# A change to a kernel

A Trainium2 kernel in Tile. Each change is traced through the code before it is run; then its result is given, and at the end why.

## The inputs

From the reference program:

~~~python
D_MODEL = 1024
BATCH = 1
SEQ = 512
DEPTH = 1
MLA_HEADS = 16
MLA_Q_RANK = 256
MLA_KV_RANK = 256
MLA_NOPE_DIM = 64
MLA_ROPE_DIM = 32
MLA_QK_DIM = MLA_NOPE_DIM + MLA_ROPE_DIM
MLA_V_DIM = D_MODEL // MLA_HEADS
ROPE_THETA = 10000.0
DIFF_HEADS = 8
DIFF_QK_DIM = 64
DIFF_V_DIM = D_MODEL // DIFF_HEADS
N_EXPERTS = 16
CAPACITY_FACTOR = 2
EXPERT_FF = 2 * D_MODEL
Q_BLOCK = 128
EPS = 1e-6
IN_COLS = (
    MLA_Q_RANK,
    MLA_KV_RANK,
    MLA_ROPE_DIM,
    DIFF_HEADS * 2 * DIFF_QK_DIM,
    DIFF_HEADS * 2 * DIFF_QK_DIM,
    DIFF_HEADS * DIFF_V_DIM,
    D_MODEL,
    D_MODEL,
)
IN_WIDTH = sum(IN_COLS)
kernel_name = "hybrid_mla_diffattn_ec_moe_block"
_drawn_inputs = setup_inputs
def setup_inputs(seed: int = 0) -> dict:
    key = jax.random.key(seed)
    ks = jax.random.split(key, 24)
    f32 = jnp.float32
    def normal(k, shape, fan_in):
        return jax.random.normal(k, shape, f32) * (fan_in ** -0.5)
    def gain(k, shape):
        return 1.0 + 0.02 * jax.random.normal(k, shape, f32)
    x = jax.random.normal(ks[0], (BATCH, SEQ, D_MODEL), f32)
    offsets = jax.random.randint(ks[1], (BATCH, 1), 0, 1024, dtype=jnp.int32)
    positions = offsets + jnp.arange(SEQ, dtype=jnp.int32)[None, :]
    return {
        "x": x,
        "positions": positions,
        "attn_norm_w": gain(ks[2], (DEPTH, D_MODEL)),
        "w_in": normal(ks[3], (DEPTH, D_MODEL, IN_WIDTH), D_MODEL),
        "b_gate": 0.02 * jax.random.normal(ks[4], (DEPTH, 2 * D_MODEL), f32),
        "mla_q_norm_w": gain(ks[5], (DEPTH, MLA_Q_RANK)),
        "mla_w_uq": normal(ks[6], (DEPTH, MLA_Q_RANK, MLA_HEADS * MLA_QK_DIM), MLA_Q_RANK),
        "mla_kv_norm_w": gain(ks[7], (DEPTH, MLA_KV_RANK)),
        "mla_w_ukv": normal(ks[8], (DEPTH, MLA_KV_RANK, MLA_HEADS * (MLA_NOPE_DIM + MLA_V_DIM)), MLA_KV_RANK),
        "mla_q_hnorm_w": gain(ks[9], (DEPTH, MLA_QK_DIM)),
        "mla_k_hnorm_w": gain(ks[10], (DEPTH, MLA_QK_DIM)),
        "diff_q_hnorm_w": gain(ks[11], (DEPTH, DIFF_QK_DIM)),
        "diff_k_hnorm_w": gain(ks[12], (DEPTH, DIFF_QK_DIM)),
        "diff_lambda": 0.1 * jax.random.normal(ks[13], (DEPTH, 4, DIFF_QK_DIM), f32),
        "diff_subln_w": gain(ks[14], (DEPTH, DIFF_V_DIM)),
        "w_out": normal(ks[15], (DEPTH, D_MODEL, D_MODEL), D_MODEL),
        "ffn_norm_w": gain(ks[16], (DEPTH, D_MODEL)),
        "router_w": normal(ks[17], (DEPTH, D_MODEL, N_EXPERTS), D_MODEL),
        "expert_w_gate": normal(ks[18], (DEPTH, N_EXPERTS, D_MODEL, EXPERT_FF), D_MODEL),
        "expert_w_up": normal(ks[19], (DEPTH, N_EXPERTS, D_MODEL, EXPERT_FF), D_MODEL),
        "expert_w_down": normal(ks[20], (DEPTH, N_EXPERTS, EXPERT_FF, D_MODEL), EXPERT_FF),
    }
def setup_inputs(seed=0):
    import zlib
    import numpy as np
    out = dict(_drawn_inputs(seed))
    spreads = {}
    factors = {'attn_norm_w': 2.892,
     'b_gate': 8.0,
     'mla_q_norm_w': 8.0,
     'mla_kv_norm_w': 8.0,
     'mla_q_hnorm_w': 8.0,
     'mla_k_hnorm_w': 8.0,
     'diff_q_hnorm_w': 4.532,
     'diff_k_hnorm_w': 4.82,
     'diff_lambda': 4.62,
     'diff_subln_w': 12.005,
     'ffn_norm_w': 3.39}
    for name, (base, spread) in spreads.items():
        noise = np.random.default_rng([zlib.crc32(name.encode()), seed]).standard_normal(out[name].shape)
        drawn = base * np.exp(spread * noise) if base else spread * noise
        out[name] = __import__('jax').numpy.asarray(drawn.astype(out[name].dtype))
    for name, factor in factors.items():
        out[name] = (out[name] * factor).astype(out[name].dtype)
    return out
~~~

## The kernel

This version passes the check below. Parts that the changes do not touch are left out, as marked.

~~~python
from itertools import chain
import numpy as np
import concourse.bacc as bacc
import concourse.bass as bass
import concourse.tile as tile
from concourse import mybir
from concourse.bass_utils import run_bass_kernel_spmd
from concourse.masks import make_identity
F32 = mybir.dt.float32
F32R = mybir.dt.float32r
I32 = mybir.dt.int32
BF16 = mybir.dt.bfloat16
AF = mybir.ActivationFunctionType
OP = mybir.AluOpType
AX = mybir.AxisListType
PSUM = bass.MemoryType.PSUM
DRAM = bass.MemoryType.DRAM
T, D, NT, KT = 512, 1024, 4, 8
EPS = 1e-6
BIG = 3.0e38
SC_MLA = 96.0 ** -0.5
PI = 3.1415925
INV_FREQ = np.float32(10000.0) ** (np.arange(0, 32, 2, dtype=np.float32) / np.float32(32))
INV_FREQ = (np.float32(1) / INV_FREQ).astype(np.float32)
NE, CAP, FF = 16, 64, 2048
ORDER = "eeeemmaxaaaahhhhbbbbbc"
NRE, NRA, NRB = (ORDER.count(c) for c in "eab")
NPR = NE // 2
def split_const(x, parts, bits=11):
    out = []
    for _ in range(parts):
        m, e = np.frexp(x)
        p = float(np.ldexp(np.trunc(np.ldexp(m, bits)), int(e) - bits))
        out.append(p)
        x = x - p
    return out
def build(tc, A, out):
    nc = tc.nc
    V, S, G, PE, SY = nc.vector, nc.scalar, nc.gpsimd, nc.tensor, nc.sync
# ... lines 40 to 42 left out
    w_ukv = A["mla_w_ukv"][0].rearrange("(k p) c -> p k c", p=128)
    w_out = A["w_out"][0].rearrange("(k p) c -> p k c", p=128)
    out2 = out[0]
    def rsqrt(pool, v, tag):
        p, n = v.shape
        yi = pool.tile([p, n], I32, name=tag + "_y", tag=tag + "_y", bufs=2)
        V.tensor_scalar(yi, v.bitcast(I32), -0.5, float(0x5F3759DF), op0=OP.mult, op1=OP.add)
        y = yi.bitcast(F32)
        a = pool.tile([p, n], F32, name=tag + "_a", tag="rs_a", bufs=2)
        for _ in range(3):
            V.scalar_tensor_tensor(a, v, -0.5, y, OP.mult, OP.mult)
            V.tensor_mul(a, a, y)
            V.scalar_tensor_tensor(y, a, 1.5, y, OP.add, OP.mult)
        return y
    def rsqrt1(pool, w, tag, V=V):
        yi = pool.tile([w.shape[0], 1], I32, name=tag + "_y", tag=tag + "_y", bufs=2)
        V.tensor_scalar(yi, w.bitcast(I32), -0.5, float(0x5F3759DF - 0x40400000), op0=OP.mult, op1=OP.add)
        y = yi.bitcast(F32)
        a = pool.tile([w.shape[0], 1], F32, name=tag + "_a", tag="rs_a", bufs=2)
        for _ in range(3):
            V.tensor_scalar(a, y, w, y, op0=OP.mult, op1=OP.mult)
            V.tensor_scalar(y, a, 1.5, y, op0=OP.add, op1=OP.mult)
        return y
    def split_evac(hi, lo, ps, col):
        S.activation(hi, ps, AF.Copy, scale=col)
        V.scalar_tensor_tensor(lo, ps, col, hi.bitcast(F32), OP.mult, OP.subtract)
    from contextlib import ExitStack
    with ExitStack() as es:
        cst = es.enter_context(tc.tile_pool(name="cst", bufs=1))
        dram = es.enter_context(tc.tile_pool(name="scratch", bufs=1, space=DRAM))
        gBd = dram.tile([D, T], F32, name="gBd")
        distd = dram.tile([128, NT * T], F32, name="distd")
        mpool = es.enter_context(tc.tile_pool(name="mrg", bufs=1))
        att, prj = ExitStack(), ExitStack()
        ps = att.enter_context(tc.tile_pool(name="ps", bufs=1, space=PSUM, reuse_waits="tile"))
        hpool = prj.enter_context(tc.tile_pool(name="hT", bufs=1, reuse_waits="tile"))
        wpool = prj.enter_context(tc.tile_pool(name="w", bufs=1, reuse_waits="tile"))
        def ps_tile(tag, name, shape=(128, 512)):
            bufs = {"s": 3, "tr": 2, "pv": 1, "pj": 2}[tag]
            return ps.tile(list(shape), F32, name=name, tag=tag, bufs=bufs)
        p0 = tc.tile_pool(name="p0", bufs=1, side="right")
        p0p = p0.__enter__()
        xt, wcr = [], []
        anw = p0p.tile([1, D], F32, name="anw")
        S.dma_start(anw, A["attn_norm_w"])
        for t in range(NT):
            xx = p0p.tile([128, D], F32, name=f"x{t}", tag="x", bufs=NT)
            SY.dma_start(xx, x_in[t * 128:(t + 1) * 128])
            xt.append(xx)
            ww = p0p.tile([128, 2, 544], F32, name=f"wc{t}", tag="wcr", bufs=4)
            SY.dma_start(ww, w_in[:, 2 * t:2 * t + 2, 0:544])
            wcr.append(ww)
        def w_raw(shape):
            return wpool.tile(list(shape), F32, name="wr", tag="wr", bufs=2)
        def w_split(src, shape, eng=None, raw=None, q=SY):
            r = raw
            if r is None:
                r = w_raw(shape)
                q.dma_start(r, src)
            hl = wpool.tile([shape[0], 2] + list(shape[1:]), F32R, name="hl", tag="hl", bufs=5)
            S.activation(hl[:, 0], r, AF.Copy)
            (eng or V).tensor_tensor(hl[:, 1], r, hl[:, 0].bitcast(F32), OP.subtract)
            return hl
        ident = cst.tile([128, 128], F32, name="ident")
        make_identity(nc, ident)
        vr = p0p.tile([48, 128], F32, name="vr")
# ... lines 109 to 118 left out
        one1 = p0p.tile([1, 128], F32, name="one1")
# ... lines 120 to 125 left out
        hTh = hpool.tile([128, KT, T], F32R, name="hTh", tag="hh")
        hTl = hpool.tile([128, KT, T], F32R, name="hTl", tag="hl")
        ssx = cst.tile([128, NT], F32, name="ssx")
        wc = []
        for t in range(NT):
            j = p0p.tile([128, D], F32, name="junk", tag="junk", bufs=2)
# ... lines 132 to 135 left out
            vx = cst.tile([128, 1], F32, name="vx", tag="vx", bufs=2)
# ... lines 137 to 149 left out
        vT = cst.tile([128, 48], F32, name="vT")
# ... lines 151 to 153 left out
        AN, BG, QN, KVN, SUB, FN, MQ, MK, DQ, DK = 0, 8, 24, 26, 28, 29, 37, 38, 39, 40
# ... lines 155 to 159 left out
        V.tensor_scalar(vT[:, BG:BG + 16], vT[:, BG:BG + 16], 0.5, None, op0=OP.mult)
        def col(j, n=128, lo=0):
            return vT[lo:n, j:j + 1]
        p0.__exit__(None, None, None)
        def proj3(p, sta, mov, first=True, last=True):
            n = len(sta)
            for k in range(n):
                (sh, sl), (mh, ml) = sta[k], mov[k]
                PE.matmul(p, sh, mh, start=first and k == 0, stop=False)
                PE.matmul(p, sh, ml, start=False, stop=False)
                PE.matmul(p, sl, mh, start=False, stop=last and k == n - 1)
        def h_sta(k, t):
            return hTh[:, k, t * 128:(t + 1) * 128], hTl[:, k, t * 128:(t + 1) * 128]
        pa1 = tc.tile_pool(name="lat", bufs=1, side="right", reuse_waits="tile")
        pa1p = pa1.__enter__()
        pa2 = tc.tile_pool(name="qkv", bufs=1, side="right", reuse_waits="tile")
        pa2p = pa2.__enter__()
        pa = tc.tile_pool(name="mla", bufs=1, side="right", reuse_waits="tile")
        pap = pa.__enter__()
        posi = cst.tile([128, NT], I32, name="posi")
        G.dma_start(posi, A["positions"][0].rearrange("(t p) -> p t", p=128))
        pi_h = cst.tile([128, NT], I32, name="pi_h")
        pi_l = cst.tile([128, NT], I32, name="pi_l")
        V.tensor_scalar(pi_h, posi, 12, None, op0=OP.arith_shift_right)
        V.tensor_scalar(pi_l, posi, 4095, None, op0=OP.bitwise_and)
        pf_h = cst.tile([128, NT], F32, name="pf_h")
        pf_l = cst.tile([128, NT], F32, name="pf_l")
        V.tensor_copy(pf_h, pi_h)
        V.tensor_copy(pf_l, pi_l)
        posf = cst.tile([128, NT], F32, name="posf")
        V.scalar_tensor_tensor(posf, pf_h, 4096.0, pf_l, OP.mult, OP.add)
        hw = pa1p.tile([128, 2, 32], F32, name="hw")
        for j, n in enumerate(("mla_q_hnorm_w", "mla_k_hnorm_w")):
            G.dma_start(hw[:, j], bass.AP(tensor=A[n].tensor, offset=A[n].offset + 64, ap=[[0, 128], [1, 32]]))
        frq = pa1p.tile([128, 16], F32, name="frq")
        for i in range(16):
            G.memset(frq[:, i:i + 1], float(INV_FREQ[i]))
        def small(name, shape, dt=F32):
            return pap.tile(list(shape), dt, name=name, tag="tb", bufs=7)
# ... lines 199 to 218 left out
        for cmp, sgn in ((OP.is_gt, -1.0), (OP.is_lt, 1.0)):
            V.tensor_scalar(w_m, r, -sgn * float(np.pi), None, op0=cmp)
            for c in c2pi[:3]:
                V.scalar_tensor_tensor(r, w_m, sgn * c, r, OP.mult, OP.add)
        cs = small("cs", [128, NT, 2, 16])
        V.tensor_copy(cs[:, :, 1], r)
        hp_ = split_const(np.pi / 2, 3)
        V.tensor_scalar(w_m, r, float(np.pi / 2), None, op0=OP.is_gt)
        V.tensor_scalar(r, r, hp_[0], None, op0=OP.add)
        for c in c2pi[:2]:
            V.scalar_tensor_tensor(r, w_m, -c, r, OP.mult, OP.add)
        V.tensor_scalar(r, r, hp_[1], hp_[2], op0=OP.add, op1=OP.add)
        V.scalar_tensor_tensor(cs[:, :, 0], w_m, -float(np.float32(2 * np.pi - c2pi[0] - c2pi[1])), r, OP.mult, OP.add)
        V.tensor_scalar(cs, cs, PI, -PI, op0=OP.min, op1=OP.max)
        csv = pa1p.tile([128, NT, 2, 16], F32, name="csv")
        S.activation(csv, cs, AF.Sin)
        CC, SS = [], []
        for j in range(2):
            cc = pa1p.tile([128, NT, 2, 16], F32, name=f"cc{j}")
            ss = pa1p.tile([128, NT, 2, 16], F32, name=f"ss{j}")
# ... lines 239 to 247 left out
        zc = pap.tile([128, NT, 512], F32, name="zc", tag="pt", bufs=2)
        kr = pa1p.tile([128, NT, 32], F32, name="kr")
        ssc = cst.tile([128, 3, NT], F32, name="ssc")
        for t in range(NT):
            for a, (c0, c1) in enumerate(((0, 256), (256, 544))):
                p = ps_tile("pj", "zcp")[:, :c1 - c0]
                proj3(p, [h_sta(k, t) for k in range(KT)],
                      [(wc[k // 2][:, 0, k % 2, c0:c1], wc[k // 2][:, 1, k % 2, c0:c1]) for k in range(KT)])
                j = pap.tile([128, 256], F32, name="junk", tag="sq", bufs=2)
                S.activation(j, p[:, :256], AF.Square, accum_out=ssc[:, a, t:t + 1])
# ... lines 258 to 262 left out
        vc = cst.tile([128, 2 * NT], F32, name="vc")
# ... lines 264 to 269 left out
        cTh = pa1p.tile([128, 4, T], F32R, name="cTh")
        cTl = pa1p.tile([128, 4, T], F32R, name="cTl")
        for a in range(4):
# ... lines 273 to 275 left out
            split_evac(cTh[:, a], cTl[:, a], p, col(QN + a))
        def rope(dst, src, cc, ss, tmp, eng):
            eng.tensor_tensor(tmp[:, :, 0], src[:, :, 1], ss[:, :, 0], OP.mult)
            eng.tensor_tensor(tmp[:, :, 1], src[:, :, 0], ss[:, :, 1], OP.mult)
            eng.tensor_tensor(dst, src, cc, OP.mult)
            eng.tensor_tensor(dst, dst, tmp, OP.add)
        krr = pa1p.tile([128, NT, 32], F32, name="krr")
        ktm = pa1p.tile([128, NT, 32], F32, name="ktm")
        rope(krr.rearrange("p t (a i) -> p t a i", a=2), kr.rearrange("p t (a i) -> p t a i", a=2),
             CC[1], SS[1], ktm.rearrange("p t (a i) -> p t a i", a=2), V)
        mrgs = [mpool.tile([128, KT // 2, T], F32, name="mrg", tag="m8", bufs=2) for _ in range(2)]
        def mrg(c):
            return mrgs[c // 4][:, c % 4]
        def gate_tile(dst, c0, bias_j):
            hl = w_split(w_in[:, :, c0:c0 + 128], (128, KT, 128))
            p = ps_tile("pj", "gate")
            proj3(p, [(hl[:, 0, k], hl[:, 1, k]) for k in range(KT)],
                  [(hTh[:, k], hTl[:, k]) for k in range(KT)])
            S.activation(dst, p, AF.Tanh, bias=col(BG + bias_j), scale=0.5)
        dst0 = pap.tile([128, NT, T], F32, name="dst0", tag="pt", bufs=2)
        prow = pap.tile([128, T], I32, name="prow", tag="pr", bufs=4)
        G.dma_start(prow, bass.AP(tensor=A["positions"].tensor, offset=A["positions"].offset, ap=[[0, 128], [1, T]]))
        ti = pap.tile([128, T], I32, name="ti", tag="pr", bufs=4)
        V.tensor_scalar(ti, prow, 12, None, op0=OP.arith_shift_right)
        V.tensor_scalar(prow, prow, 4095, None, op0=OP.bitwise_and)
        tl = pap.tile([128, T], F32, name="tl", tag="pr", bufs=4)
        V.tensor_copy(tl, prow)
        th = pap.tile([128, T], F32, name="th", tag="pr", bufs=4)
        V.tensor_copy(th, ti)
        for t in range(NT):
            V.tensor_scalar(dst0[:, t], th, pf_h[:, t:t + 1], 4096.0, op0=OP.subtract, op1=OP.mult)
            V.scalar_tensor_tensor(dst0[:, t], tl, pf_l[:, t:t + 1], dst0[:, t], OP.subtract, OP.add)
            V.scalar_tensor_tensor(dst0[:, t], dst0[:, t], -1.0, dst0[:, t], OP.mult, OP.max)
        SY.dma_start(distd[:, :], dst0.rearrange("p t k -> p (t k)"))
        lm = pap.tile([128, 4, 64], F32, name="lm", tag="sq", bufs=2)
        G.dma_start(lm, bass.AP(tensor=A["diff_lambda"].tensor, offset=A["diff_lambda"].offset,
                                ap=[[0, 128], [64, 4], [1, 64]]))
        lj = pap.tile([128, 64], F32, name="lj", tag="tb", bufs=7)
        ls = cst.tile([128, 2], F32, name="ls")
# ... lines 315 to 318 left out
        nlam = cst.tile([128, 1], F32, name="nlam")
        V.tensor_tensor(nlam, ls[:, 1:2], ls[:, 0:1], OP.subtract)
        V.tensor_scalar(nlam, nlam, -(0.8 - 0.6 * 1.0), None, op0=OP.add)
        def mla_group(g):
            uq = w_split(w_uq[:, :, g * 384:(g + 1) * 384], (128, 2, 384))
            ukv = w_split(w_ukv[:, :, g * 512:(g + 1) * 512], (128, 2, 512))
            q = pa2p.tile([128, NT, 4, 96], F32, name="q", tag="q", bufs=2)
            kv = pa2p.tile([128, NT, 4, 64], F32, name="kv", tag="kv", bufs=2)
            kn = pa2p.tile([128, NT, 4, 96], F32, name="kn", tag="kn", bufs=2)
            ss = pap.tile([128, 2, NT, 4], F32, name="ss", tag="ss", bufs=2)
            for t in range(NT):
# ... lines 330 to 332 left out
                sq = pap.tile([128, 384], F32, name="sq", tag="sq", bufs=2)
# ... lines 334 to 339 left out
                sq = pap.tile([128, 384], F32, name="sq", tag="sq", bufs=2)
# ... lines 341 to 346 left out
            vq = pap.tile([128, 32], F32, name="vq", tag="vq", bufs=2)
            V.tensor_scalar(vq, ss.rearrange("p a t h -> p (a t h)"), 1.0 / 96, EPS, op0=OP.mult, op1=OP.add)
            rq = rsqrt(pap, vq, "rq")
            eng = V if g == 0 else G
            q16 = q.rearrange("p t h d -> p (t h) d")
            k16 = kn.rearrange("p t h d -> p (t h) d")
# ... lines 353 to 355 left out
            tmp = pap.tile([128, NT, 4, 32], F32, name="tmp", tag="tmp", bufs=1)
# ... lines 357 to 365 left out
        def mla_head(g, i, q, kn, kv):
            qT = pap.tile([96, 2, T], F32R, name="qT", tag="qT", bufs=2)
            kT = pap.tile([96, 2, T], F32R, name="kT", tag="kT", bufs=2)
# ... lines 369 to 373 left out
            PT = pap.tile([128, NT, T], F32, name="PT", tag="pt", bufs=2)
            for t in range(NT):
# ... lines 376 to 378 left out
                st = pap.tile([128, 3], F32, name="st", tag="st", bufs=6)
                V.tensor_reduce(st[:, 0:1], p, AX.X, OP.max, negate=True)
                pr = pap.tile([128, T], F32, name="pr", tag="pr", bufs=4)
# ... lines 382 to 398 left out
        for g in range(4):
            if g < 3:
                grp[g + 1] = None
            for pair in range(2):
# ... lines 403 to 413 left out
                gs = pap.tile([128, T], F32, name="gs", tag="pr", bufs=4)
# ... lines 415 to 421 left out
        xpool = es.enter_context(tc.tile_pool(name="xm", bufs=1, side="right", reuse_waits="tile"))
        pb3 = ExitStack()
        pbhp = pb3.enter_context(tc.tile_pool(name="dst", bufs=1, side="right", reuse_waits="tile"))
        pbnp = pb3.enter_context(tc.tile_pool(name="dbn", bufs=1, side="right", reuse_waits="tile"))
        pb1p = pb3.enter_context(tc.tile_pool(name="dqk", bufs=1, side="right", reuse_waits="tile"))
        pb = tc.tile_pool(name="dif", bufs=1, side="right", reuse_waits="tile")
        pbp = pb.__enter__()
        def diff_proj(h):
            wq = []
            for i in range(4):
# ... lines 432 to 436 left out
                hl = wpool.tile([128, 2, 2, 384], F32R, name="hl", tag="hl", bufs=5)
# ... lines 438 to 441 left out
            qkv = pbp.tile([128, NT, 384], F32, name="qkv", tag="qkv", bufs=3)
            ss = pbp.tile([128, NT, 4], F32, name="ss", tag="ss", bufs=2)
            for t in range(NT):
# ... lines 445 to 447 left out
                sq = pbnp.tile([128, 256], F32, name="sq", tag="sq", bufs=2)
# ... lines 449 to 452 left out
            vq = pbp.tile([128, 16], F32, name="vq", tag="vq", bufs=2)
            V.tensor_scalar(vq, ss.rearrange("p t a -> p (t a)"), 1.0 / 64, EPS, op0=OP.mult, op1=OP.add)
            rq = rsqrt(pbp, vq, "rq")
            qk2 = pb1p.tile([128, NT, 4, 64], F32, name="qk2", tag="qk2", bufs=2)
# ... lines 457 to 460 left out
            gB = pbp.tile([128, T], F32, name="gB", tag="gB", bufs=2)
# ... lines 462 to 465 left out
        def diff_head(h, qkv, qk2, gB):
# ... lines 467 to 470 left out
            KH = [pbhp.tile([128, T], F32R, name="KH", tag="KH", bufs=2) for _ in range(2)]
# ... lines 472 to 474 left out
            QS = [pbhp.tile([128, T], F32R, name="QS", tag="QS", bufs=2) for _ in range(2)]
# ... lines 476 to 485 left out
            o = pbp.tile([128, NT, 128], F32, name="o", tag="o", bufs=2)
            oss = pbp.tile([128, NT], F32, name="oss", tag="oss", bufs=2)
            for t in range(NT):
                sl = slice(t * 128, (t + 1) * 128)
                bias = pbnp.tile([128, T], F32, name="bias", tag="bias", bufs=2)
                G.tensor_scalar(bias, dist[:, t], slope, None, op0=OP.mult)
                st = pbp.tile([128, 6], F32, name="st", tag="st", bufs=4)
                prs = []
                for m in range(2):
# ... lines 495 to 497 left out
                    ns = pbnp.tile([128, T], F32, name="ns", tag="ns", bufs=3)
                    V.tensor_tensor_reduce(ns, p, bias, 1.0, BIG, OP.add, OP.min, st[:, m:m + 1])
                    pr = pbp.tile([128, T], F32, name="pr", tag="pr", bufs=4)
# ... lines 501 to 503 left out
                cc = pbp.tile([128, 1], F32, name="cc", tag="cc", bufs=4)
# ... lines 505 to 510 left out
                AT = pbp.tile([128, T], F32, name="AT", tag="AT", bufs=3)
                if t % 2:
                    S.activation(AT, p, AF.Copy)
                else:
                    V.tensor_copy(AT, p)
                p = ps_tile("pv", "pvd")[:, :128]
# ... lines 517 to 519 left out
                j = pbp.tile([128, 128], F32, name="junk", tag="oj", bufs=2)
                S.activation(j, o[:, t], AF.Square, accum_out=oss[:, t:t + 1])
                yield
            finish(h, o, oss, gB)
        def finish(h, o, oss, gB):
            vo = pbp.tile([128, NT], F32, name="vo", tag="vo", bufs=2)
            V.tensor_scalar(vo, oss, 1.0 / 128, EPS, op0=OP.mult, op1=OP.add)
            ro = rsqrt(pbp, vo, "ro")
            V.tensor_tensor(o, o, ro[:, :, None].to_broadcast([128, NT, 128]), OP.mult)
            p = ps_tile("tr", "oT")
            for t in range(NT):
                PE.transpose(p[:, t * 128:(t + 1) * 128], o[:, t], ident)
            V.scalar_tensor_tensor(gB, p, col(SUB), gB, OP.mult, OP.mult)
            V.tensor_tensor(mrg(h), mrg(h), gB, OP.add)
        KL = [pbhp.tile([128, T], F32R, name=f"KL{m}") for m in range(2)]
        for m in range(2):
# ... lines 536 to 538 left out
        for _ in range(5):
            next(proj)
        dist = pbhp.tile([128, NT, T], F32, name="dist")
        SY.dma_start(dist.rearrange("p t k -> p (t k)"), distd[:, :])
        xm = xpool.tile([128, NT, D], F32, name="xm")
        for t in range(NT):
            SY.dma_start(xm[:, t], x_in[t * 128:(t + 1) * 128])
        for _ in range(2):
            next(proj)
        rw = xpool.tile([128, KT, NE], F32, name="rw")
        SY.dma_start(rw, A["router_w"][0].rearrange("(k p) e -> p k e", p=128))
        V.tensor_tensor(rw, rw, vT[:, FN:FN + 8, None].to_broadcast([128, KT, NE]), OP.mult)
        last = iter(())
        for h in range(8):
            at = diff_head(h, *res[h])
            next(proj, None)
            for t in range(NT):
                next(at)
                if t == 0:
                    for _ in last:
                        pass
                next(proj, None)
            last = at
        for _ in last:
# ... lines 563 to 566 left out
        ringH = es.enter_context(tc.tile_pool(name="ringH", bufs=1, reuse_waits="tile"))
        wpool = att.enter_context(tc.tile_pool(name="wo", bufs=1, reuse_waits="tile"))
        def wo_view(n, i):
            return w_out[:, 2 * i:2 * i + 2, n * 512:(n + 1) * 512]
        def wo_split(n):
            return [w_split(wo_view(n, i), (128, 2, 512), eng=G if n == 0 and i == 3 else None,
                            raw=raw1[:, i - 2] if n == 1 and i > 1 else None) for i in range(4)]
        sc = wpool.tile([NE, 1024], F32, name="sc")
        wo0 = wo_split(0)
        mt_ = [ringH.tile([128, 2, KT, 128], F32R, name="mt", tag="wh", bufs=NT) for _ in range(NT)]
        ringX = es.enter_context(tc.tile_pool(name="ringX", bufs=1, side="right", reuse_waits="tile"))
        ringE = es.enter_context(tc.tile_pool(name="ringE", bufs=1, side="right", reuse_waits="tile"))
        mo = es.enter_context(tc.tile_pool(name="moe", bufs=1, side="right", reuse_waits="tile"))
        ringA = es.enter_context(tc.tile_pool(name="ringA", bufs=1, side="right", reuse_waits="tile"))
        wg = A["expert_w_gate"][0]
        wu = A["expert_w_up"][0]
        wd = A["expert_w_down"][0]
        rings = {"m": (lambda: mpool, "m8", 2), "e": (lambda: ringE, "we", NRE), "a": (lambda: ringA, "wa", NRA),
                 "b": (lambda: ringB, "wb", NRB), "h": (lambda: ringH, "wh", NT), "c": (lambda: ringC, "wc", 1),
                 "x": (lambda: ringX, "wx", 1)}
        order = ORDER + ORDER.replace("x", "").replace("c", "")
        lap = "".join(c for c in ORDER if c not in "xmc")
        order += lap * (3 * KT * NE // len(lap))
        def slot_tile(pool, tag, n, shape=(128, FF)):
            return pool().tile(list(shape), F32, name="w" + tag, tag=tag, bufs=n)
        def chunks():
            i = 0
            for e in range(NE):
                srcs = [w[e, k * 128:(k + 1) * 128] for w in (wg, wu) for k in range(KT)]
                wd_e = wd[e].rearrange("(i j p) d -> i p j d", j=2, p=128)
                srcs += [wd_e[i] for i in range(8)]
                for src in srcs:
                    pool, tag, n = rings[order[i]]
                    i += 1
                    w = slot_tile(pool, tag, n)
                    if len(src.shape) == 3:
                        w = w.rearrange("p (j d) -> p j d", j=2)
                    if e == NE - 1 and src is srcs[-1]:
                        for j in range(2):
                            SY.dma_start(w[:, j], src[:, j])
                    else:
                        SY.dma_start(w, src)
                    yield w
        stream = chunks()
        early = [next(stream) for _ in range(5)]
        raw1 = slot_tile(*rings["a"], shape=(128, 2, 2, 512))
        for i in range(2):
            SY.dma_start(raw1[:, i], wo_view(1, 2 + i))
        early += [next(stream) for _ in range(2)]
        stream = chain(early, stream)
        for c0, c1 in ((0, 2), (2, 4), (4, 6), (6, 7), (7, 8)):
            for t in range(NT):
                hi, lo = mt_[t][:, 0, c0:c1], mt_[t][:, 1, c0:c1]
                m = mrgs[c0 // 4][:, c0 % 4:(c1 - 1) % 4 + 1, t * 128:(t + 1) * 128]
                S.activation(hi, m, AF.Copy)
                V.tensor_sub(lo, m, hi.bitcast(F32))
        lt = cst.tile([128, 128], BF16, name="lt")
        G.memset(lt, 1.0)
        G.affine_select(out=lt, in_=lt, compare_op=OP.is_gt, fill=0.0, base=0, pattern=[[1, 128]],
                        channel_multiplier=-1)
        on_b = cst.tile([128, 128], BF16, name="on_b")
        G.memset(on_b, 1.0)
        io = cst.tile([128, CAP], F32, name="io")
        G.iota(io, pattern=[[1, CAP]], base=1, channel_multiplier=0, allow_small_or_imprecise_dtypes=True)
        tok = cst.tile([128, NT], F32, name="tok")
        G.iota(tok, pattern=[[128, NT]], base=0, channel_multiplier=1, allow_small_or_imprecise_dtypes=True)
        half = cst.tile([128, 1], F32, name="half")
        G.memset(half[:64], 0.0)
        G.memset(half[64:], 1.0)
        aff = mo.tile([128, NT, NE], F32, name="aff")
        rrs = mo.tile([128, NT], F32, name="rrs")
        ssr = mo.tile([128, NT, 3], F32, name="ssr")
        def wo_part(p, t, wo, ks):
            proj3(p, [(mt_[t][:, 0, k], mt_[t][:, 1, k]) for k in ks],
                  [(wo[k // 2][:, 0, k % 2], wo[k // 2][:, 1, k % 2]) for k in ks], ks[0] == 0, ks[-1] == KT - 1)
        def wo_evac(p, t, n, parts=1):
            w = 512 // parts
            for i in range(parts):
                xs = xm[:, t, n * 512 + i * w:n * 512 + (i + 1) * w]
                V.scalar_tensor_tensor(xs, p[:, i * w:(i + 1) * w], 0.5, xs, OP.mult, OP.add)
                j = mo.tile([128, 512], F32, name="junk", tag="ys", bufs=1)
                S.activation(j[:, :w], xs, AF.Square, accum_out=ssr[:, t, n + i:n + i + 1])
        def xm_part(t, k0, n, xT, eng):
            p = ps_tile("tr", "xmT")[:, :n * 128]
            for k in range(n):
                PE.transpose(p[:, k * 128:(k + 1) * 128], xm[:, t, (k0 + k) * 128:(k0 + k + 1) * 128], ident)
            dst = xT[:, k0:k0 + n].rearrange("p k q -> p (k q)")
            if eng is S:
                S.activation(dst, p, AF.Copy)
            else:
                V.tensor_copy(dst, p)
        top = mo.tile([NE, 2, CAP], F32, name="top")
        dsts = []
        def route(t, xT):
            st = mo.tile([128, 6], F32, name="st", tag="st", bufs=4)
            V.tensor_scalar(st[:, 0:1], ssr[:, t, 0:1], ssr[:, t, 1:2], D * EPS, op0=OP.add, op1=OP.add)
            V.tensor_scalar(st[:, 1:2], st[:, 0:1], ssr[:, t, 2:3], -0.5 / D, op0=OP.add, op1=OP.mult)
            rr = rsqrt1(mo, st[:, 1:2], "rr", G if t == NT - 1 else V)
            p = ps_tile("s", "lg")[:, :NE]
            for k in range(KT):
                PE.matmul(p, xT[:, k], rw[:, k], start=k == 0, stop=k == KT - 1)
            V.tensor_reduce(st[:, 2:3], p, AX.X, OP.max, negate=True)
            V.tensor_tensor(st[:, 5:6], st[:, 2:3], rr, OP.mult)
            lg = mo.tile([128, NE], F32, name="lg", tag="lg", bufs=2)
            S.activation(lg, p, AF.Exp, bias=st[:, 5:6], scale=rr, accum_out=st[:, 3:4])
            V.reciprocal(st[:, 4:5], st[:, 3:4])
            V.tensor_scalar(aff[:, t], lg, st[:, 4:5], None, op0=OP.mult)
            pA = ps_tile("pv", "affT")[:NE, :128]
            PE.transpose(pA, aff[:, t], ident)
            if t == NT - 1:
                dsts.append(pA)
            else:
                S.activation(dsts[t], pA, AF.Copy)
            V.tensor_copy(rrs[:, t:t + 1], rr)
        for n in range(2):
            wo = wo0 if n == 0 else wo_split(1)
            if n == 0:
                wps = [ps_tile(g_, "wo") for g_ in ("pj", "pj", "s", "s")]
# ... lines 685 to 692 left out
            m3 = sc[:, 448:576]
            mt = sc[:, 576:832]
            mu = m01[:, :128]
            dsts += [m01[:, :128], m01[:, 128:], m2[:, CAP:]]
            for t in range(NT):
                xT = wpool.tile([128, KT, 128], F32, name="xT", tag="wr", bufs=2)
                xm_part(t, 0, 4, xT, S)
                p = ps_tile("pj" if t else "s", "wo")
                wo_part(p, t, wo, list(range(KT)))
                wo_evac(p, t, 1, 2)
                xm_part(t, 4, 2, xT, V)
                xm_part(t, 6, 2, xT, S)
                route(t, xT)
        def largest(a, b, out, c=None):
            for r8 in range(CAP // 8):
                sl = slice(r8 * 8, r8 * 8 + 8)
                V.max(out[:, sl], a)
                if r8 < CAP // 8 - 1:
                    V.match_replace(b, out[:, sl], a, -1.0)
                    a, b, c = b, c or a, None
        largest(m01, mt, m2[:, :CAP])
        largest(m2, mt[:, :CAP + 128], top[:, 0])
        largest(dsts[3], mu, top[:, 1], m3)
        thr = mo.tile([NE, 1], F32, name="thr")
        rev = top[:, 1]
        rev = bass.AP(tensor=rev.tensor, offset=rev.offset + CAP - 1, ap=[list(rev.ap[0]), [-1, CAP]])
        V.tensor_tensor(top[:, 0], top[:, 0], rev, OP.max)
        V.tensor_reduce(thr, top[:, 0], AX.X, OP.min)
        pt_ = ps_tile("s", "thr")[:, :NE]
        PE.matmul(pt_, thr.to_broadcast([NE, 128]), ident[:NE, :NE], start=True, stop=True)
        mk = mo.tile([128, 2, NT, NE], BF16, name="mk")
        thb = pt_[:, None, :].to_broadcast([128, NT, NE])
        V.tensor_tensor(mk[:, 0], aff, thb, OP.is_gt)
        V.tensor_tensor(mk[:, 1], aff, thb, OP.is_equal)
        pr_ = ps_tile("s", "pre")[:, :128].rearrange("p (a t e) -> p a t e", a=2, t=NT)
        PE.matmul(pr_, lt, mk, start=True, stop=False)
        for t in range(NT - 1):
            n = NT - 1 - t
            PE.matmul(pr_[:, :, t + 1:], on_b, mk[:, :, t, None, :].to_broadcast([128, 2, n, NE]),
                      start=False, stop=False)
        for t in range(NT):
            PE.matmul(pr_[:, 1], on_b, mk[:, 0, t, None, :].to_broadcast([128, NT, NE]),
                      start=False, stop=t == NT - 1)
        s2 = mo.tile([128, 2, NT, NE], F32, name="s2")
        V.scalar_tensor_tensor(s2, pr_, 1.0, mk, OP.add, OP.mult)
        slot = mo.tile([128, NT, NE], F32, name="slot")
        V.tensor_tensor(slot, s2[:, 0], s2[:, 1], OP.add)
        tg = mo.tile([128, NT, NE, 2], F32, name="tg")
        V.tensor_copy(tg[:, :, :, 0], tok[:, :, None].to_broadcast([128, NT, NE]))
        V.tensor_copy(tg[:, :, :, 1], aff)
        att.close()
        mo2 = es.enter_context(tc.tile_pool(name="moe2", bufs=1, reuse_waits="tile"))
        ringB = es.enter_context(tc.tile_pool(name="ringB", bufs=1, reuse_waits="tile"))
        ringC = es.enter_context(tc.tile_pool(name="ringC", bufs=1, reuse_waits="tile"))
        mps = es.enter_context(tc.tile_pool(name="mps", bufs=1, space=PSUM, reuse_waits="tile"))
        out_rows = out2.rearrange("t (a c) -> (t a) c", a=2)
        def one_hot(pr):
            oh = mo2.tile([128, NT, 2, CAP], F32, name="oh", tag="oh", bufs=1)
            V.tensor_tensor(oh, io[:, None, None, :].to_broadcast([128, NT, 2, CAP]),
                            slot[:, :, 2 * pr:2 * pr + 2, None].to_broadcast([128, NT, 2, CAP]), OP.is_equal)
            return oh
        def combine(pr):
            oh = one_hot(pr)
            V.tensor_tensor(oh, oh, aff[:, :, 2 * pr:2 * pr + 2, None].to_broadcast([128, NT, 2, CAP]), OP.mult)
            yield
            p = mps.tile([128, T], F32, name="ohTp", tag="tr", bufs=2)
            for t in range(NT):
                PE.transpose(p[:, t * 128:(t + 1) * 128], oh[:, t].rearrange("p a s -> p (a s)"), ident)
            S.activation(ohT, p, AF.Copy)
            yield
            for t in range(NT):
                for n in range(2):
                    p = mps.tile([128, 512], F32, name="comb", tag="tr", bufs=2)
                    PE.matmul(p, ohT[:, t * 128:(t + 1) * 128], ysp[:, n], start=True, stop=True)
                    sl = slice(n * 512, (n + 1) * 512)
                    a = acc[t // 2][:, t % 2]
                    V.tensor_tensor(a[:, sl], (a if pr else xm[:, t])[:, sl], p, OP.add)
                    yield
            if pr == NPR - 2:
                for t in range(NT):
                    G.dma_start(out2[t * 128:(t + 1) * 128], acc[t // 2][:, t % 2])
        def gather(pr):
            ohr = mo2.tile([128, NT, 2, CAP], F32, name="ohr", tag="ohr", bufs=1)
            if pr == 0:
                for t in range(NT):
                    for a in range(2):
                        V.tensor_scalar(ohr[:, t, a], io, slot[:, t, a:a + 1], rrs[:, t:t + 1],
                                        op0=OP.is_equal, op1=OP.mult)
            else:
                oh = one_hot(pr)
                V.tensor_tensor(ohr, oh, rrs[:, :, None, None].to_broadcast([128, NT, 2, CAP]), OP.mult)
            xT = mo.tile([128, KT, 128], F32, name="xeT", tag="xeT", bufs=1)
            got[pr] = xT, None, None
            n = 1 if pr == 0 else 4
            for k0 in range(0, KT, n):
                p = mps.tile([128, n, 128], F32, name="xeTp", tag="tr", bufs=2)
                for k in range(n):
                    kk = k0 + k
                    for t in range(NT):
                        PE.matmul(p[:, k], xm[:, t, kk * 128:(kk + 1) * 128],
                                  ohr[:, t].rearrange("p a s -> p (a s)"), start=t == 0, stop=t == NT - 1)
                V.tensor_tensor(xT[:, k0:k0 + n], p,
                                vT[:, FN + k0:FN + k0 + n, None].to_broadcast([128, n, 128]), OP.mult)
                yield
            if pr < NPR - 1:
                return
            sidx = mo.tile([128, 2], I32, name="sidx")
            gate = mo.tile([128, 2], F32, name="gate")
            got[pr] = xT, sidx, gate
            p = mps.tile([128, 4], F32, name="sg", tag="tr", bufs=2)
            for a in range(2):
                for hf in range(2):
                    for t in range(NT):
                        PE.matmul(p[hf * 64:(hf + 1) * 64, 2 * a:2 * a + 2], oh[:, t, a], tg[:, t, 2 * pr + a],
                                  start=t == 0, stop=t == NT - 1)
            pp = p.rearrange("p (a b) -> p a b", b=2)
            V.tensor_scalar(sidx, pp[:, :, 0], 2.0, half, op0=OP.mult, op1=OP.add)
            V.tensor_copy(gate, pp[:, :, 1])
            yield
        got = {}
        comb = iter(())
        first = gather(0)
        next(first)
        for e in range(NE):
            pr, par_ = divmod(e, 2)
            if par_ == 0:
                cur, sidx, gate = got[pr]
            gu = []
            for w in (wg, wu):
                pp = [mps.tile([128, 512], F32, name="gu", tag="gu", bufs=5) for _ in range(2)]
                for k in range(KT):
                    if e == 0 and w is wg:
                        next(first, None)
                    next(comb, None)
                    wt = next(stream)
                    for j in range(2):
                        for hf in range(2):
                            PE.matmul(pp[j][hf * 64:(hf + 1) * 64], cur[:, k, par_ * 64:(par_ + 1) * 64],
                                      wt[:, hf * 1024 + j * 512:hf * 1024 + (j + 1) * 512],
                                      start=k == 0, stop=k == KT - 1)
                gu.append(pp)
                if w is wg:
                    if e == 0:
                        hh = ringX.tile([128, 2, 1024], F32, name="hh", tag="wx", bufs=1)
# ... lines 837 to 842 left out
            for j in range(2):
                p = mps.tile([128, 512], F32, name="hTp", tag="tr", bufs=2)
# ... lines 845 to 848 left out
                if j:
                    S.activation(dst, p, AF.Copy)
                else:
                    V.tensor_copy(dst, p)
            if par_ == 1 and pr + 1 < NPR:
                for _ in gather(pr + 1):
                    pass
            y = mps.tile([128, 512], F32, name="y", tag="y", bufs=1)
            for i in range(8):
                wt = next(stream)
                for j in range(2):
                    kt = 2 * i + j
# ... lines 861 to 864 left out
            if pr == NPR - 1:
                ys = mo.tile([128, 512], F32, name="ys", tag="ys", bufs=1)
                V.tensor_scalar(ys, y, gate[:, par_:par_ + 1], None, op0=OP.mult)
                G.indirect_dma_start(out=out_rows, out_offset=bass.IndirectOffsetOnAxis(ap=sidx[:, par_:par_ + 1], axis=0),
                                     in_=ys, in_offset=None, compute_op=OP.add)
                continue
            if e == 0:
                yo = ringC.tile([128, FF], F32, name="yo", tag="wc", bufs=1)
# ... lines 873 to 876 left out
            if e == 1:
                acc = [mpool.tile([128, 2, D], F32, name="acc", tag="m8", bufs=2) for _ in range(2)]
            if par_:
                comb = combine(pr)
INS = ["x", "positions", "attn_norm_w", "w_in", "b_gate", "mla_q_norm_w", "mla_w_uq", "mla_kv_norm_w",
       "mla_w_ukv", "mla_q_hnorm_w", "mla_k_hnorm_w", "diff_q_hnorm_w", "diff_k_hnorm_w", "diff_lambda",
       "diff_subln_w", "w_out", "ffn_norm_w", "router_w", "expert_w_gate", "expert_w_up", "expert_w_down"]
def kernel(**inputs):
    nc = bacc.Bacc("TRN2", target_bir_lowering=False, num_devices=1)
    arrays, aps = {}, {}
    for name in INS:
        a = np.ascontiguousarray(inputs[name])
        arrays[f"in_{name}_dram"] = a
        aps[name] = nc.dram_tensor(f"in_{name}_dram", a.shape, mybir.dt.from_np(a.dtype), kind="ExternalInput").ap()
    out = nc.dram_tensor("out_0_dram", (1, T, D), F32, kind="ExternalOutput").ap()
    with tile.TileContext(nc) as tc:
        build(tc, aps, out)
    r = run_bass_kernel_spmd(nc, [arrays], core_ids=[0])
    return r.results[0]["out_0_dram"]
~~~

## The check

Each version is built for the chip and then run in the instruction-level simulator with its race detector on. The run must end, and the outputs must be finite and agree with the reference within bounds. A version can fail by a data race, a semaphore race, a deadlock, NaN or inf, wrong values, a read of memory that it has not written, or a refusal by the build. The simulator fills memory that was never written with NaN and refuses most reads of bytes that still belong to an earlier tile. Tile gives a tile its slot at its first write; tiles of one tag take their slots in the order in which the code first writes them, while other ready work may be reordered; a deadlock over slots is found when the kernel is built. The race detector takes semaphore waits and drains, with what follows from them, as order. Queue order serves between TensorE's matmuls and transposes, except in the row-tile case below; on another engine it does not order a compute instruction's write after an earlier compute instruction's read, whatever the distance. It also counts as data races, when nothing orders them, two engines on one PSUM bank and 32-partition quadrant, reads included; two matmuls from different row tiles of one tiling mode into one bank and quadrant; and two Pool instructions in which different Q7 cores both read or both write the same 16 partitions, the cores being counted from each operand's start partition. A wait on an engine's compute instruction covers its earlier compute instructions. Most reads of SBUF or PSUM bytes last written under another tensor's name are refused, padding included.

## Change 1, to the kernel above

~~~diff
--- before.py
+++ after.py
@@ -23,8 +23,9 @@
 INV_FREQ = np.float32(10000.0) ** (np.arange(0, 32, 2, dtype=np.float32) / np.float32(32))
 INV_FREQ = (np.float32(1) / INV_FREQ).astype(np.float32)
 NE, CAP, FF = 16, 64, 2048
-ORDER = "eeeemmaxaaaahhhhbbbbbc"
-NRE, NRA, NRB = (ORDER.count(c) for c in "eab")
+FIRST = "EExaAMAHHbcBB"
+SECOND = "EEAAabMHHBB"
+LAP = "EEAAabHHBB"
 NPR = NE // 2
 def split_const(x, parts, bits=11):
     out = []
@@ -283,9 +284,9 @@
         ktm = pa1p.tile([128, NT, 32], F32, name="ktm")
         rope(krr.rearrange("p t (a i) -> p t a i", a=2), kr.rearrange("p t (a i) -> p t a i", a=2),
              CC[1], SS[1], ktm.rearrange("p t (a i) -> p t a i", a=2), V)
-        mrgs = [mpool.tile([128, KT // 2, T], F32, name="mrg", tag="m8", bufs=2) for _ in range(2)]
+        mrgs = mpool.tile([128, KT, T], F32, name="mrg", tag="m16", bufs=1)
         def mrg(c):
-            return mrgs[c // 4][:, c % 4]
+            return mrgs[:, c]
         def gate_tile(dst, c0, bias_j):
             hl = w_split(w_in[:, :, c0:c0 + 128], (128, KT, 128))
             p = ps_tile("pj", "gate")
@@ -573,43 +574,47 @@
                             raw=raw1[:, i - 2] if n == 1 and i > 1 else None) for i in range(4)]
         sc = wpool.tile([NE, 1024], F32, name="sc")
         wo0 = wo_split(0)
-        mt_ = [ringH.tile([128, 2, KT, 128], F32R, name="mt", tag="wh", bufs=NT) for _ in range(NT)]
+        mt2 = [ringH.tile([128, 2, 2, KT, 128], F32R, name="mt", tag="wH", bufs=2) for _ in range(2)]
+        mt_ = [mt2[t // 2][:, t % 2] for t in range(NT)]
         ringX = es.enter_context(tc.tile_pool(name="ringX", bufs=1, side="right", reuse_waits="tile"))
         ringE = es.enter_context(tc.tile_pool(name="ringE", bufs=1, side="right", reuse_waits="tile"))
         mo = es.enter_context(tc.tile_pool(name="moe", bufs=1, side="right", reuse_waits="tile"))
         ringA = es.enter_context(tc.tile_pool(name="ringA", bufs=1, side="right", reuse_waits="tile"))
-        wg = A["expert_w_gate"][0]
-        wu = A["expert_w_up"][0]
-        wd = A["expert_w_down"][0]
-        rings = {"m": (lambda: mpool, "m8", 2), "e": (lambda: ringE, "we", NRE), "a": (lambda: ringA, "wa", NRA),
-                 "b": (lambda: ringB, "wb", NRB), "h": (lambda: ringH, "wh", NT), "c": (lambda: ringC, "wc", 1),
-                 "x": (lambda: ringX, "wx", 1)}
-        order = ORDER + ORDER.replace("x", "").replace("c", "")
-        lap = "".join(c for c in ORDER if c not in "xmc")
-        order += lap * (3 * KT * NE // len(lap))
-        def slot_tile(pool, tag, n, shape=(128, FF)):
-            return pool().tile(list(shape), F32, name="w" + tag, tag=tag, bufs=n)
+        ew = A["expert_w"]
+        rings = {"M": (lambda: mpool, 1), "E": (lambda: ringE, 2), "A": (lambda: ringA, 2), "a": (lambda: ringA, 1),
+                 "B": (lambda: ringB, 2), "b": (lambda: ringB, 1), "H": (lambda: ringH, 2), "c": (lambda: ringC, 1),
+                 "x": (lambda: ringX, 1)}
+        order = FIRST + SECOND + LAP * (2 * NE)
+        def slot_tile(kind, shape=None):
+            pool, n = rings[kind]
+            tag = "m16" if kind == "M" else "w" + kind
+            return pool().tile(list(shape or (128, FF * (2 if kind.isupper() else 1))), F32, name=tag, tag=tag, bufs=n)
         def chunks():
-            i = 0
+            kinds = iter(order)
             for e in range(NE):
-                srcs = [w[e, k * 128:(k + 1) * 128] for w in (wg, wu) for k in range(KT)]
-                wd_e = wd[e].rearrange("(i j p) d -> i p j d", j=2, p=128)
-                srcs += [wd_e[i] for i in range(8)]
-                for src in srcs:
-                    pool, tag, n = rings[order[i]]
-                    i += 1
-                    w = slot_tile(pool, tag, n)
-                    if len(src.shape) == 3:
-                        w = w.rearrange("p (j d) -> p j d", j=2)
-                    if e == NE - 1 and src is srcs[-1]:
-                        for j in range(2):
-                            SY.dma_start(w[:, j], src[:, j])
+                for c in range(12):
+                    kind = next(kinds)
+                    src = ew[e, c]
+                    if kind.isupper():
+                        w = slot_tile(kind)
+                        if e == NE - 1 and c == 11:
+                            for lo, hi in ((0, 2048), (2048, 3072), (3072, 4096)):
+                                SY.dma_start(w[:, lo:hi], src[:, lo:hi])
+                        else:
+                            SY.dma_start(w, src)
+                        parts = w[:, :FF], w[:, FF:]
                     else:
-                        SY.dma_start(w, src)
-                    yield w
+                        parts = []
+                    for i in range(2):
+                        if kind.isupper():
+                            w = parts[i]
+                        else:
+                            w = slot_tile(kind if i == 0 else next(kinds))
+                            SY.dma_start(w, src[:, i * FF:(i + 1) * FF])
+                        yield w.rearrange("p (j d) -> p j d", j=2) if c >= 8 else w
         stream = chunks()
-        early = [next(stream) for _ in range(5)]
-        raw1 = slot_tile(*rings["a"], shape=(128, 2, 2, 512))
+        early = [next(stream) for _ in range(6)]
+        raw1 = slot_tile("A", shape=(128, 2, 2, 512))
         for i in range(2):
             SY.dma_start(raw1[:, i], wo_view(1, 2 + i))
         early += [next(stream) for _ in range(2)]
@@ -617,7 +622,7 @@
         for c0, c1 in ((0, 2), (2, 4), (4, 6), (6, 7), (7, 8)):
             for t in range(NT):
                 hi, lo = mt_[t][:, 0, c0:c1], mt_[t][:, 1, c0:c1]
-                m = mrgs[c0 // 4][:, c0 % 4:(c1 - 1) % 4 + 1, t * 128:(t + 1) * 128]
+                m = mrgs[:, c0:c1, t * 128:(t + 1) * 128]
                 S.activation(hi, m, AF.Copy)
                 V.tensor_sub(lo, m, hi.bitcast(F32))
         lt = cst.tile([128, 128], BF16, name="lt")
@@ -765,12 +770,12 @@
                     p = mps.tile([128, 512], F32, name="comb", tag="tr", bufs=2)
                     PE.matmul(p, ohT[:, t * 128:(t + 1) * 128], ysp[:, n], start=True, stop=True)
                     sl = slice(n * 512, (n + 1) * 512)
-                    a = acc[t // 2][:, t % 2]
+                    a = acc[:, t]
                     V.tensor_tensor(a[:, sl], (a if pr else xm[:, t])[:, sl], p, OP.add)
                     yield
             if pr == NPR - 2:
                 for t in range(NT):
-                    G.dma_start(out2[t * 128:(t + 1) * 128], acc[t // 2][:, t % 2])
+                    G.dma_start(out2[t * 128:(t + 1) * 128], acc[:, t])
         def gather(pr):
             ohr = mo2.tile([128, NT, 2, CAP], F32, name="ohr", tag="ohr", bufs=1)
             if pr == 0:
@@ -818,10 +823,10 @@
             if par_ == 0:
                 cur, sidx, gate = got[pr]
             gu = []
-            for w in (wg, wu):
+            for up in range(2):
                 pp = [mps.tile([128, 512], F32, name="gu", tag="gu", bufs=5) for _ in range(2)]
                 for k in range(KT):
-                    if e == 0 and w is wg:
+                    if e == 0 and not up:
                         next(first, None)
                     next(comb, None)
                     wt = next(stream)
@@ -831,7 +836,7 @@
                                       wt[:, hf * 1024 + j * 512:hf * 1024 + (j + 1) * 512],
                                       start=k == 0, stop=k == KT - 1)
                 gu.append(pp)
-                if w is wg:
+                if not up:
                     if e == 0:
                         hh = ringX.tile([128, 2, 1024], F32, name="hh", tag="wx", bufs=1)
                     hid, hT = hh[:, 0], hh[:, 1].rearrange("p (k q) -> p k q", k=8)
@@ -875,13 +880,21 @@
             S.activation(ysp[own, 0], y[:64], AF.Copy)
             V.tensor_copy(ysp[own, 1], y[64:])
             if e == 1:
-                acc = [mpool.tile([128, 2, D], F32, name="acc", tag="m8", bufs=2) for _ in range(2)]
+                acc = mpool.tile([128, NT, D], F32, name="acc", tag="m16", bufs=1)
             if par_:
                 comb = combine(pr)
 INS = ["x", "positions", "attn_norm_w", "w_in", "b_gate", "mla_q_norm_w", "mla_w_uq", "mla_kv_norm_w",
        "mla_w_ukv", "mla_q_hnorm_w", "mla_k_hnorm_w", "diff_q_hnorm_w", "diff_k_hnorm_w", "diff_lambda",
-       "diff_subln_w", "w_out", "ffn_norm_w", "router_w", "expert_w_gate", "expert_w_up", "expert_w_down"]
+       "diff_subln_w", "w_out", "ffn_norm_w", "router_w", "expert_w"]
+def by_chunk(gate, up, down):
+    out = np.empty((NE, 12, 128, 2 * FF), np.float32)
+    for i, w in enumerate((gate, up)):
+        out[:, 4 * i:4 * i + 4].reshape(NE, 4, 128, 2, FF)[...] = w[0].reshape(NE, 4, 2, 128, FF).swapaxes(2, 3)
+    out[:, 8:].reshape(NE, 4, 128, 4, D)[...] = down[0].reshape(NE, 4, 4, 128, D).swapaxes(2, 3)
+    return out
 def kernel(**inputs):
+    inputs = dict(inputs)
+    inputs["expert_w"] = by_chunk(*(np.asarray(inputs.pop("expert_w_" + n)) for n in ("gate", "up", "down")))
     nc = bacc.Bacc("TRN2", target_bir_lowering=False, num_devices=1)
     arrays, aps = {}, {}
     for name in INS:
~~~

### Trace

1. The diff, hunk by hunk.
 - Constants: `FIRST`, `SECOND` and `LAP` replace `ORDER`, `NRE`, `NRA` and `NRB`.
 - `mrgs`: two `m8` tiles become one `[128, 8, 512]` tile, tag `m16`, bufs 1.
 - `mt_`: four `wh` tiles become views of two `wH` tiles.
 - Rings: tags `wE`, `wA`, `wa`, `wB`, `wb`, `wH`, `wx`, `wc`, `m16`. `chunks` reads `ew[e, c]`, and `early` takes 6, then `raw1`, then 2.
 - Split loop: `m` now indexes `mrgs[:, c0:c1, ...]`.
 - `combine`: uses `acc[:, t]`.
 - Expert loop: `for up in range(2)`.
 - `acc`: one `m16` tile.
 - Host: `by_chunk` builds `expert_w`.

2. Space. The old `ORDER` has 4 e, 5 a and 5 b, with 2 m, 4 h, x and c, at 8192 bytes each. The new sizes are E 2 × 16384 = 32 KiB (was 32) and A 32 + a 8 = 40 (was 40). B plus b is 40 (was 40), H is 32 (was 32), m16 is 16 (was 16), and x and c are 8 each. Each pool keeps its total. Growth is zero.

3. Does a lowercase kind ever lack its partner? `FIRST` parses as E, E, xa, A, M, A, H, H, bc, B, B, which is 11 chunks. `SECOND` parses as E, E, A, A, ab, M, H, H, B, B, which is 10. `LAP` is E, E, A, A, ab, H, H, B, B, which is 9. The total is 21 + 9·32 = 309 chunks against 192 needed. Pairs stay aligned because each string ends on a whole chunk. The last chunk, 191, is at 191 − 21 = 170, and 170 mod 9 = 8, so it is a B. It takes the three-way DMA 0:2048, 2048:3072, 3072:4096, which covers all 4096 columns.

4. Early pulls. Six `next` calls yield E, E (two halves each), x and a. `raw1` then takes the first `wA` slot, and two more calls yield the two halves of the first A. The generator stops at A's second yield, so neither M, H, B nor c is touched and `ringB` and `ringC` are not needed yet. `raw1` is 2048 floats in a 4096-float slot, and only its written bytes are read by `w_split(..., raw=raw1[:, i - 2])`.

5. Could the wider `wA` slots deadlock? The order of first writes is `raw1`, A0, A1. A1 reuses `raw1`'s slot and is written in the second part of expert 0, after `wo_split(1)` has read `raw1` in program order. `wo_split(1)` needs `wr` and `hl` slots and nothing from A1. A later A waits for matmuls of an earlier A, and those precede it in stream order. No cycle appears.

6. Tag `m16`, one slot, in order: `mrgs`, M of `FIRST`, M of `SECOND`, `acc`. The first M is chunk 4, traced in expert 0 at `up` k = 0, after the split loop's last reads of `mrgs`. The second M is chunk 11 + 5 = 16, in expert 1 (chunks 12 to 23), at its chunk 4, again `up` k = 0. `acc` is first written in `combine(0)`, advanced during expert 2, after both. `LAP` holds no M, so `acc` keeps the slot until its `G.dma_start`. Every waiter depends only on earlier readers.

7. Tags shared with non-stream tiles. `wx`: x is read at expert 0 gate k = 4, and `hh` (8 KiB) is created after gate k = 7. `wc`: c is the second half of chunk 8, read at down i = 1, and `yo` is created after the down loop. `slot_tile` forms "wx" and "wc", which match those tags. `wH`: both `mt` tiles are last read by `wo_part(t=3)`, and the first H is at `up` k = 4 of expert 0. Each closes on program order of readers.

8. Expert 0 by hand: gate chunks E, E, xa, A give k 0–1, 2–3, 4–5, 6–7. Up chunks M, A, H, H give the same k pairs. Down chunks bc, B, B and `SECOND`'s E give i 0–1 up to 6–7. That is 16 + 8 yields, which matches the consumer. The first two B tiles take fresh slots. The third is in expert 1 at its chunk 7 and waits for a B read in expert 0.

9. Do the host bytes match? Gate: `w[0].reshape(NE, 4, 2, 128, FF).swapaxes(2, 3)` puts row (2c + j)·128 + p at chunk c, partition p, columns j·2048 onward, so `w[:, :FF]` is k = 2c. Up goes to chunks 4–7. Down: row (4c + q)·128 + p is at columns q·1024. Half h viewed as `(j d)` gives q = 2h + j, so i = 2c + h and kt = 2i + j. Could `reshape(...)[...] =` write into a copy? Each reshape only splits the last axis of a slice, so numpy returns a view, and all 12 chunks are filled.

10. Operand legality. `ew[e, c]` is `[128, 4096]` with 16 KiB rows on both sides, one partition dimension first. The Trainium skill's DMA page takes partitions from dim 0 only, and later steps here stay inside the row. Halves are 2D, and down halves become `[128, 2, 1024]` as before. The lines of the down matmul are left out, so only that shape is compared.

11. `mrgs[:, c0:c1]`: for (6, 7) the old form was tile 1, columns 2:3, which is the same head. `mrg(c)` covers 0 to 7. `mt_[t]` is `[128, 2, 8, 128]`, written for all t and all c ranges, so `mt_[t][:, 0, k]` reads written bytes under the name `mt`. Several engines now touch one `mrgs` tile on disjoint columns, and overlaps are tracked by address, so this costs at most waiting.

12. `acc[:, t]` is written for every t and both n when `pr` is 0, before any later pass reads it. `up` replaces the test `w is wg`, with the same truth on the first trip. PSUM tiles, their tags and the matmul start flags are untouched, so bank sharing is as it was.

13. Forecast. The riskiest new access is M's DMA into the single `m16` slot over `mrgs`, then `acc` over the second M. It is closed by the split reads in `V.tensor_sub(lo, m, ...)` and by M's matmuls, all traced before the next first write. The chunk layout and tag capacities also close. The version is expected to pass.

Verdict before the run: it passes the check (chance of passing: 91 in 100).

### Result

The version passed the check. It also gave the right result on a Trainium2 chip.

## Why change 1 passed

A near version deadlocked:

~~~text
DeadlockException: Deadlock detected!
Tile oh_7364 (needed by I-7365, InstTensorTensor from kernel.py::756) is waiting for a slot of tag 'oh' (without tag= or offset=, a tile's tag is its name) of pool 'moe2' (bufs=1); all of that tag's slots are held by oh_7083.
Tile wx_6792 (needed by I-6793, InstDMACopy from kernel.py::613) is waiting for a slot of tag 'wx' (without tag= or offset=, a tile's tag is its name) of pool 'ringX' (bufs=1); all of that tag's slots are held by hh_6787.
[cut]
~~~

From that version to this one:

~~~diff
--- before.py
+++ after.py
@@ -24,5 +24,5 @@
 INV_FREQ = (np.float32(1) / INV_FREQ).astype(np.float32)
 NE, CAP, FF = 16, 64, 2048
-FIRST = "EEAAxaMHHbcBB"
+FIRST = "EExaAMAHHbcBB"
 SECOND = "EEAAabMHHBB"
 LAP = "EEAAabHHBB"
@@ -614,9 +614,9 @@
                         yield w.rearrange("p (j d) -> p j d", j=2) if c >= 8 else w
         stream = chunks()
-        early = [next(stream) for _ in range(4)]
-        raw1 = slot_tile("a", shape=(128, 2, 2, 512))
+        early = [next(stream) for _ in range(6)]
+        raw1 = slot_tile("A", shape=(128, 2, 2, 512))
         for i in range(2):
             SY.dma_start(raw1[:, i], wo_view(1, 2 + i))
-        early += [next(stream) for _ in range(4)]
+        early += [next(stream) for _ in range(2)]
         stream = chain(early, stream)
         for c0, c1 in ((0, 2), (2, 4), (4, 6), (6, 7), (7, 8)):
~~~

The place most likely to break is tag `wx`, which has one slot. Both the stream's `x` chunk and `hh = ringX.tile(...)` use it. `hh` is created only at `e == 0`, after gate k = 7, and every later expert uses it through `hid, hT`, so it never gives the slot back in time for another stream tile.

`FIRST = "EExaAMAHHbcBB"` makes `x` the first half of chunk 2. It is written before `hh` and read at expert 0's gate k = 4, so its last reader precedes `hh`.

The near version had `FIRST = "EEAAxaMHHbcBB"`. There `x` is the first half of chunk 4, taken at `up` k = 0, after `hh`. Its message says so: `wx_6792` waits for tag `wx`, held by `hh_6787`. The up matmuls need that chunk, and the rest of the expert that uses `hh` follows them, which closes a cycle. The `oh` line is likely a consequence.

The rule is slot order within a tag, from the check's statement, and the message confirms it. The earlier kernel was protected because `x` was stream tile 7 of `ORDER`, the last gate tile. The near version was refused while being built; this one passed and was right on the chip.

The trace in hindsight. The forecast was right. Step 7 decided it: `x` is read at gate k = 4 and `hh` is created after gate k = 7. Step 8's chunk list for expert 0 supports it. Recounted: 11 + 10 + 9·32 = 309 chunks, 192 needed, last chunk 191 a B, second M at chunk 16, third B at chunk 19. One detail of step 7 is false: `mt2[0]` holds t = 0 and 1, so its last read is `wo_part` at t = 1 of n = 1, and only `mt2[1]` is last read at t = 3. Both reads still precede the first H, so its conclusion stands. Step 13 named `m16` as the riskiest access rather than `wx`, though its own argument closes. The pass settles the slot questions of steps 5 to 7 and the host layout of step 9, including the down matmul lines left out in step 10.

To carry over. When a streamed ring order is rewritten and a one-slot tag is shared with a long-lived tile that never gives the slot back in time for another stream tile, count at which loop trip the streamed tile is taken and check that its last read comes before the long-lived tile's first write.
